# A change to a kernel

A Trainium2 kernel in raw Bass. Each change is traced through the code before it is run; then its result is given, and at the end why.

## The inputs

From the reference program:

~~~python
D_MODEL = 1024
BATCH = 1
SEQ = 256
DEPTH = 2
GRID_W = 64
CTX_LEN = 256
N_MIXERS = 2
D_FF = 4 * D_MODEL
N_MOD = 6
NORM_EPS = 1e-6
MLA_HEADS = 8
MLA_NOPE = 128
MLA_ROPE = 64
MLA_V = 128
MLA_Q_RANK = 384
MLA_KV_RANK = 256
ROPE_BASE = 10000.0
Q_BLOCK = 128
GLA_HEADS = 4
GLA_DK = D_MODEL // 2 // GLA_HEADS
GLA_DV = D_MODEL // GLA_HEADS
GLA_GATE_RANK = 16
GLA_TAU = 16.0
GLA_CHUNK = 64
D_FF_2 = 4 * D_MODEL
CONV_W = 3
ML_HEADS = 8
ML_DV = D_MODEL // ML_HEADS
ML_DQK = ML_DV // 2
ML_QK_COLS = 2 * ML_HEADS * ML_DQK
ML_QKV_COLS = ML_QK_COLS + ML_HEADS * ML_DV
ML_PROJ_COLS = ML_QKV_COLS + ML_HEADS * ML_DV
ML_CHUNK = 128
EPS = 1e-6
N_CONV_LAYERS = (DEPTH + N_MIXERS - 1) // N_MIXERS
N_MLSTM_LAYERS = DEPTH // N_MIXERS
_drawn_inputs = setup_inputs
def setup_inputs(seed=0):
    out = dict(first_inputs(seed))
    for name, value in second_inputs(seed + 1).items():
        if name != "x":
            out[name + "_2"] = value
    return out
def setup_inputs(seed=0):
    import zlib
    import numpy as np
    out = dict(_drawn_inputs(seed))
    spreads = {}
    factors = {'mla_g_q': 8.0,
     'mla_g_kv': 3.829,
     'gla_g_o': 46.477,
     'ml_norm_w_2': 50.682,
     'gla_b_gate': 3.088}
    for name, (base, spread) in spreads.items():
        noise = np.random.default_rng([zlib.crc32(name.encode()), seed]).standard_normal(out[name].shape)
        drawn = base * np.exp(spread * noise) if base else spread * noise
        out[name] = jnp.asarray(drawn.astype(out[name].dtype))
    for name, factor in factors.items():
        out[name] = (out[name] * factor).astype(out[name].dtype)
    return out
~~~

## The kernel

This version passes the check below. Parts that the changes do not touch are left out, as marked.

~~~python
import math
from contextlib import ExitStack
import numpy as np
import concourse.bass as bass
from concourse import mybir
F32 = mybir.dt.float32
F32R = mybir.dt.float32r
BF16 = mybir.dt.bfloat16
I32 = mybir.dt.int32
ALU = mybir.AluOpType
ACT = mybir.ActivationFunctionType
AX = mybir.AxisListType
D = 1024
# ... lines 14 to 22 left out
    at = [0]
    def add(name, a):
        full = np.zeros((128, a.shape[1]), np.float32)
# ... lines 26 to 56 left out
    half = 32
# ... lines 58 to 67 left out
class Table:
# ... lines 69 to 71 left out
    def put(self, key, mark):
        if self.counting:
            assert key not in self.value, key
            self.value[key] = mark
        assert self.value[key] == mark, key
    def __call__(self, *key):
        if self.counting and key not in self.value:
# ... lines 79 to 82 left out
        self.sem, self.at, self.n = sem, at, 0
    def up(self, *key, by=1):
        self.n += by
        if key:
            self.at.put(key, (self.sem, self.n))
        return self.sem, by
# ... lines 89 to 93 left out
    def wait_ge(self, sem, value):
        if value > self.seen.get(id(sem), 0):
            self.seen[id(sem)] = value
            self.e.wait_ge(sem, value)
class BankUse:
    def __init__(self, banks, key, b, n):
        self.banks, self.key, self.b, self.n = banks, key, b, n
# ... lines 101 to 105 left out
    def filled(self, part=0):
        return self.banks.full[self.b].up("full", part, *self.key)
    def full(self, part=0):
        return self.banks.at("full", part, *self.key)
# ... lines 110 to 115 left out
        self.aps, self.full, self.empty, self.at = aps, full, empty, at
# ... lines 117 to 121 left out
    def take(self, *key):
        b = self.queue.pop(0)
        n = self.uses[b]
        self.uses[b] += 1
        if self.at.counting:
            assert key not in self.place, key
            self.place[key] = (b, n)
        assert self.place[key] == (b, n)
        return BankUse(self, key, b, n)
# ... lines 131 to 133 left out
    def of(self, *key):
        b, n = self.place.get(key, (0, 0)) if self.at.counting else self.place[key]
        return BankUse(self, key, b, n)
class Ring:
    def __init__(self, bufs, at):
        self.bufs, self.at = bufs, at
# ... lines 140 to 144 left out
    def take(self, *key):
        i = self.n % len(self.bufs)
        self.n += 1
        self.place[key] = i
        self.order.append(key)
        return self.bufs[i]
# ... lines 151 to 156 left out
    def of(self, *key):
        return self.bufs[self.place.get(key, 0) if self.at.counting else self.place[key]]
# ... lines 159 to 161 left out
    def then_inc(self, sem, by=1):
        return self
    def wait_ge(self, sem, value):
        return self
    def dma_start(self, *a, **k):
        return self
# ... lines 168 to 171 left out
    def activation(self, *a, **k):
        return self
    def tensor_tensor(self, *a, **k):
        return self
    def tensor_scalar(self, *a, **k):
        return self
# ... lines 178 to 195 left out
def ada_units():
    units = []
    for li, part in ADA_ORDER:
        types = (1,) if (li in (1, 3) and part > 1) else (0, 1)
        if part == 0:
            units.append(((li, 0), ("none",), ("rows", li)))
        for ch in range(2):
            for kk in range(4):
                end = None
                if kk == 3:
                    end = ("finish", li, part, ch, types, ch == 1)
                elif part == 0 and ch == 0 and kk == 1:
                    end = ("columns", li)
# ... lines 209 to 211 left out
CHUNK = {(0, 1, 1): 0}
# ... lines 213 to 215 left out
class Walk:
    def __init__(self, n_blocks, split, unit, close):
        self.n_blocks, self.split, self.unit, self.close = n_blocks, split, unit, close
        self.at = self.cut = 0
        self.units = list(UNITS)
        self.open, self.done, self.closing = set(), set(), []
        self.lag, self.rate, self.credit = 3, 0.0, 0.0
        self.quiet = ()
        self.low_by_pool = False
    def step(self):
        key, unit, end = self.units.pop(0)
        self.unit(unit)
# ... lines 228 to 234 stand in the diff
            _, key, end = self.closing.pop(0)
            self.close(end)
            if end[0] == "finish" and end[5]:
# ... lines 238 to 245 left out
        if self.at in self.quiet:
# ... lines 247 to 259 left out
        for key in keys:
# ... lines 261 to 267 left out
    def cut_next(self, pool=False):
        if self.cut < self.n_blocks:
            self.split(self.cut, pool)
            self.cut += 1
    def take(self):
        n = self.at
        while self.cut < min(n + NSPL, self.n_blocks):
            self.cut_next(self.low_by_pool)
        self.at += 1
        self.pump()
        return n
# ... lines 279 to 301 left out
        for kk in range(0, D, 256):
# ... lines 303 to 335 left out
class Kern:
    def __init__(self, nc, A, out, ctx):
        self.A, self.out = A, out
        self.at = at = Table()
        self.ctx, self.nc = ctx, nc
        self.signals = []
        def sig(name):
            self.signals.append(Signal(ctx.enter_context(nc.semaphore(name)), at))
            return self.signals[-1]
        def sem(name):
            return ctx.enter_context(nc.semaphore(name))
        aps = [ctx.enter_context(nc.psum_tensor(f"bank{i}", [128, 512], F32)) for i in range(8)]
        self.banks = Banks(aps, [sig(f"bank_full{i}") for i in range(8)], [sem(f"bank_empty{i}") for i in range(8)], at)
        self.blocks = list(weight_stream(A))
        self.ident_in, self.ones_in, self.c_in = sig("ident_in"), sig("ones_in"), sig("c_in")
        self.x_in = [sig(f"x_in{t}") for t in range(4)]
        self.ctx2_in = sig("ctx2_in")
        self.raw_in = [sig(f"raw_in{i}") for i in range(NRAW)]
        self.pool_zero = sig("pool_zero")
        self.ada_early = [sig(f"ada_early{i}") for i in range(NADA)]
        self.ada_in = [sig(f"ada_in{i}") for i in range(NADA)]
        self.rows_in = sig("rows_in")
        self.mla_in, self.gla_in, self.gla_in2 = sig("mla_consts_in"), sig("gla_consts_in"), sig("gla_gate_in")
        self.conv_in, self.ml_in, self.ml_in2 = sig("conv_taps_in"), sig("mlstm_consts_in"), sig("mlstm_norm_in")
        self.out_done = sig("out_done")
# ... lines 361 to 366 stand in the diff
        self.y_gated, self.x_dve = sig("y_gated"), sig("x_dve")
        self.u_hi, self.u_sq, self.u_lo = sig("u_hi"), sig("u_sq"), sig("u_lo")
        self.act_own, self.dve_own, self.pool_own = sig("act_own"), sig("dve_own"), sig("pool_own")
        self.cq_scaled, self.cq_hi, self.o_hi, self.roped = sig("cq_scaled"), sig("cq_hi"), sig("o_hi"), sig("roped")
        self.score_max, self.p_exp, self.p_scaled = sig("score_max"), sig("p_exp"), sig("p_scaled")
        self.log_act, self.gate, self.decay, self.k_end = sig("log_act"), sig("gate"), sig("decay"), sig("k_end")
        self.qk_scaled, self.state, self.att = sig("qk_scaled"), sig("state"), sig("att")
# ... lines 374 to 378 left out
        self.zeroed, self.sigmoid = sig("zeroed"), sig("sigmoid")
        self.lay_out()
    def lay_out(self):
        nc, ctx, at = self.nc, self.ctx, self.at
        def sb(name, shape, dt=F32, stack=ctx):
            return stack.enter_context(nc.sbuf_tensor(name, shape, dt))
        self.X = sb("X", [128, 4, D])
# ... lines 386 to 400 stand in the diff
        self.minus_half = sb("minus_half", [128, 16])
        self.silu_t = self.Y[:, 3840:3936]
        self.bgc = sb("bgc", [128, 2, 80])
        self.mod = sb("mod", [128, 2, 4, 2, 8])
# ... lines 405 to 425 left out
        for li in range(4):
# ... lines 427 to 495 left out
        self.at.counting = False
    def cap(self, name):
        a, n = CONST_SLICES[name]
        return self.A["consts"][:, a:a + n]
# ... lines 500 to 521 left out
def pe_program(pe, k):
    w, ps, at = Waits(pe), k.banks, k.at
    HHL = (k.HH, k.HL)
# ... lines 525 to 534 left out
    def mm(o, st, mv, start=True, stop=True):
        return pe.matmul(o, st, mv, start=start, stop=stop, skip_group_check=True)
    def block_ready(n):
        w.wait_ge(*at("w hi", n))
        w.wait_ge(*at("w lo", n))
# ... lines 540 to 546 left out
    def close(c):
        if c[0] == "columns":
# ... lines 549 to 552 left out
            w.wait_ge(*at("ident"))
            pe.transpose(b[:, 0:48], k.gb[0:48, 0, 0:128], k.ident[0:48, 0:48])
            pe.transpose(b[:, 48:80], k.gb[0:32, 1, 0:128], k.ident[0:32, 0:32]).then_inc(*b.filled())
            ps.give(b)
        elif c[0] == "finish":
            li, part, ch, types = c[1:5]
            n = CHUNK[li, part, ch]
            w.wait_ge(*at("ada sum", n, 3))
            w.wait_ge(*at("ones"))
            if part in (2, 5):
# ... lines 563 to 579 stand in the diff
        for t in (hf * 2, hf * 2 + 1):
            for kp, b in zip(kps, bs):
                w.wait_ge(*b.before())
                w.wait_ge(*at("row", li, which, t, kp // 2))
                for j in range(2):
                    kk, c = kp * 2 + j, j * 256 + (t % 2) * 128
                    p = pe.transpose(b[:, c:c + 128], k.Y4[:, t, kk * 128:kk * 128 + 128], k.ident[:])
                if t % 2:
                    p.then_inc(*b.filled())
        return bs
    def hidden_ready(li, which):
        made = (0, 1) if which == 0 or LAYERS[li]["both"] else (1,)
        def ready(kt):
            for hf in made:
                w.wait_ge(*at("hidden", li, which, hf, kt // 2))
        return ready
    def proj_feat(key, nblocks, c0, c1, ready, first=0, late=None):
        for nb in range(first, first + nblocks):
            bs = [ps.take(*key, nb * 2), ps.take(*key, nb * 2 + 1)]
            for kk in range(2):
# ... lines 600 to 611 left out
                if kk == 0:
                    p.then_inc(*k.w_used.up("w used", n))
# ... lines 614 to 616 left out
    def proj_feat_halves(key, li, which, rest):
        slots = walk.take4(False)
        bs = [ps.take(*key, n) for n in range(4)]
        for hf in range(2):
            c = hf * 256
            for nb in range(2):
                for kk in range(2):
# ... lines 624 to 627 left out
                    for m in range(2):
                        b = bs[nb * 2 + m]
                        w.wait_ge(*b.before())
                        for q in range(4):
                            kt = kk * 4 + q
                            w.wait_ge(*at("hidden hi", li, which, hf, kt // 2))
# ... lines 634 to 640 left out
                    elif hf == 1:
                        p.then_inc(*k.w_used.up("w used", n))
# ... lines 643 to 645 left out
    def proj_tok_halves(key, tiles, li, which, rest):
        slots = walk.take4(False)
        bs = {t: ps.take(*key, 0, t) for t in tiles}
        for hf in range(len(tiles) // 2):
            for kk in range(4):
# ... lines 651 to 653 left out
                for t in (hf * 2, hf * 2 + 1):
                    w.wait_ge(*bs[t].before())
                    for q in range(2):
                        kt = kk * 2 + q
                        w.wait_ge(*at("hidden", li, which, hf, kk))
# ... lines 659 to 662 left out
                if kk < 3 and t == tiles[-1]:
                    p.then_inc(*k.w_used.up("w used", slots[kk]))
        block_used_with(slots[3], bs[tiles[-1]])
# ... lines 666 to 672 stand in the diff
            for kk in range(4):
                if kk in among:
                    among[kk]()
# ... lines 676 to 686 stand in the diff
                        p.then_inc(*bs[t].filled())
                if kk == 3:
                    block_used_with(n, bs[tiles[-1]])
                else:
                    p.then_inc(*k.w_used.up("w used", n))
            ps.give(*[bs[t] for t in tiles])
    def gate_proj(key, ready):
# ... lines 694 to 704 left out
    def proj_last(key, src, tiles, ready, off, among={}):
        H1, H2 = src
        li, part = key[1:]
        proj_tok(key, src, tiles, ready, nhs=(0,), off=off, among=among)
# ... lines 709 to 739 left out
        key, nxt = ("y", li, part), NEXT[li, part]
# ... lines 741 to 743 left out
        nli, which, both = nxt
# ... lines 745 to 754 left out
    def mlp(li):
        tiles = layer_tiles(li)
        c0, N = tiles[0] * 128, len(tiles) * 128
        UH, UL = k.U[li]
        ready = hidden_ready(li, 1)
        if N == 256:
            rest()
        for q in range(4):
# ... lines 763 to 765 left out
            elif q == 0:
                proj_feat(("u", li, q), 4, c0, c0 + N, lambda kt: w.wait_ge(*at("hidden hi", li, 1, 1, kt // 2)),
                          late=lambda kt: at("hidden", li, 1, 1, kt // 2))
            else:
                proj_feat(("u", li, q), 4, c0, c0 + N, ready)
            def u_ready(kt, q=q):
                w.wait_ge(*at("u lo", li, q, kt))
            if q < 3:
                proj_tok(("y", li, 5 if q == 3 else (5, q)), (UH, UL), tiles, u_ready, off=tiles[0])
            else:
# ... lines 776 to 782 stand in the diff
            w.wait_ge(*b.before())
            for t in range(4):
                if f == 5:
                    w.wait_ge(*ps.of("ckv", 0, t).is_empty())
                else:
                    w.wait_ge(*at("cq scaled", 0 if f < 3 else 1, t))
                p = pe.transpose(b[0:wd, t * 128:t * 128 + 128], k.CQ[:, t, f * 128:f * 128 + wd], k.ident[:])
            p.then_inc(*b.filled())
            ps.give(b)
        def rope(key, x, x_in):
# ... lines 793 to 795 left out
            mm(b[0:64, 0:256], k.rot, x[:, 256:512]).then_inc(*b.filled())
# ... lines 797 to 898 left out
    def gla():
        ready = hidden_ready(1, 0)
# ... lines 901 to 1018 left out
        def gated(fp):
# ... lines 1020 to 1037 left out
    def conv():
        ready = hidden_ready(2, 0)
# ... lines 1040 to 1056 left out
    def mlstm():
        ready = hidden_ready(3, 0)
# ... lines 1059 to 1235 left out
        for kk in range(4):
# ... lines 1237 to 1248 left out
    def columns(ch, part):
# ... lines 1250 to 1273 left out
    def last_columns():
# ... lines 1275 to 1279 left out
    for li in range(4):
# ... lines 1281 to 1290 left out
def act_program(act, k):
    w, ps, at = Waits(act), k.banks, k.at
    own = k.act_own
    def split(n, pool):
        m = math.prod(k.size(n))
        w.wait_ge(*at("raw", NDIRECT + n))
        if n >= NSPL:
            w.wait_ge(*at("w used", n - NSPL))
# ... lines 1299 to 1306 stand in the diff
        n = 1
        for d in src.shape[1:]:
            n *= d
        w.wait_ge(*junk_free[0])
        act.activation(k.junk[:, 0:n], src, ACT.Square, accum_out=dst).then_inc(*done.up())
# ... lines 1312 to 1314 left out
        for half in range(2):
# ... lines 1316 to 1318 left out
    def prep(li, which, t, x):
        for half in range(2):
            w.wait_ge(*x[half])
            sum_of_squares(k.X[:, t, half * 512:half * 512 + 512], k.xsq[:, t, half:half + 1], k.sq_sum)
        at.put(("x sq", li, which, t), k.sq_sum.last())
    def make(li, which, hf, kps=range(4)):
        pi = 2 * which
        for kp in kps:
            b = ps.of("h", li, which, hf, kp)
            t1 = k.ta.take("h", li, which, hf, kp)
            w.wait_ge(*b.full())
            w.wait_ge(*k.ta.before())
            for part in (pi + which, pi + which + 1):
                w.wait_ge(*(at("mod", li, part) if li + which else at("mod half", part, kp // 2)))
            for j in range(2):
                kk = kp * 2 + j
                a = act.activation(t1[:, j * 256:j * 256 + 256], b[:, j * 256:j * 256 + 256], ACT.Identity,
                                   scale=k.mod[:, li % 2, pi + 1, hf, kk:kk + 1], bias=k.mod[:, li % 2, pi, hf, kk:kk + 1])
            a.then_inc(*b.emptied())
# ... lines 1338 to 1359 left out
    def proj_tok(tiles, out, nhs=(0, 1), among={}):
        for nh in nhs:
            for kk in range(4):
                if kk in among:
                    among[kk]()
                walk.take()
            if 4 in among:
                among[4]()
            for t in tiles:
                out(nh, t)
    def proj_last(li, part, tiles):
        proj_tok(tiles, y_out(li, part), nhs=(0,))
# ... lines 1372 to 1375 left out
    def y_out(li, part):
        def out(nh, t):
            b = ps.of("y", li, part, nh, t)
            w.wait_ge(*(b.full() if part == 2 else b.is_empty()))
            src = b[:, :] if part == 2 else k.Y4[:, t, nh * 512:nh * 512 + 512]
# ... lines 1381 to 1431 left out
        tiles = layer_tiles(li)
# ... lines 1433 to 1545 left out
    def gla():
        def k_out(nh, t):
            if t % 2 == 0:
# ... lines 1549 to 1551 left out
                act.activation(dst, b[:, :], ACT.Copy).then_inc(*b.emptied())
        def v_out(nh, t):
            if t % 2 == 0:
# ... lines 1555 to 1557 left out
                act.activation(dst, b[:, :], ACT.Copy).then_inc(*b.emptied())
        def log_gates(ts):
# ... lines 1560 to 1564 left out
                w.wait_ge(*own.last())
                act.activation(g, g, ACT.Exp, scale=-1.0).then_inc(*own.up())
            w.wait_ge(*own.last())
            w.wait_ge(*at("ones"))
            for r, t in steps:
                g = k.gx[:, r, t, :]
                act.activation(g, g, ACT.Ln, bias=k.ones[:, 0:1]).then_inc(*k.log_act.up("log act", r, t))
        def q_out(n):
            b = ps.of("gq", n)
            w.wait_ge(*b.full())
            act.activation(k.gqT[:, n, :], b[:, 0:256], ACT.Copy, scale=128.0 ** -0.5).then_inc(*b.emptied())
        proj_tok_halves([0, 1, 2, 3], k_out, rest)
        walk.take()
        proj_tok([0, 1, 2, 3], v_out, nhs=(0,))
        log_gates((0, 1))
        proj_tok([0, 1, 2, 3], v_out, nhs=(1,))
# ... lines 1581 to 1588 left out
        def decays(n):
# ... lines 1590 to 1593 left out
            if n == 0:
                w.wait_ge(*at("k end ctx", 1, 1))
# ... lines 1596 to 1603 left out
            if n >= 2:
                w.wait_ge(*at("k end used", n - 2))
# ... lines 1606 to 1638 left out
        def gated(fp):
# ... lines 1640 to 1642 left out
        walk.low_by_pool = True
# ... lines 1644 to 1650 left out
        walk.low_by_pool = False
        proj_last(1, 2, [2, 3])
    def conv():
        def c_out(n):
# ... lines 1655 to 1658 left out
            if g:
                w.wait_ge(*at("conv lo", n - 2))
            act.activation(k.cv[i][:], b[:, :], ACT.Copy).then_inc(*b.emptied())
        def b_out(n):
            w.wait_ge(*at("conv gated", n))
            act.activation(k.BH[:, n, :], k.cv[n % 2][:], ACT.Copy).then_inc(*k.conv_hi.up("conv hi", n))
# ... lines 1665 to 1674 left out
    def mlstm():
        def k_out(nh, t):
            if t % 2 == 0:
                b = ps.of("mk", nh, t)
                w.wait_ge(*b.full())
                act.activation(k.mKC[:, t, :], b[:, :], ACT.Copy).then_inc(*b.emptied())
        def v_out(nh, t):
            if t % 2 == 0:
# ... lines 1683 to 1685 left out
                act.activation(dst, b[:, :].rearrange("p (h n) -> p h n", h=4), ACT.Copy).then_inc(*b.emptied())
        proj_tok_halves([0, 1], k_out, rest)
        walk.take()
        def gates():
            fv = k.mgt[:, :, :, 8:16]
            w.wait_ge(*ps.of("mg").is_empty())
            act.activation(k.mfa[:], fv, ACT.Abs).then_inc(*own.up())
            w.wait_ge(*own.last())
            act.activation(k.mfa[:], k.mfa[:], ACT.Exp, scale=-1.0).then_inc(*own.up())
            w.wait_ge(*own.last())
            w.wait_ge(*at("ones"))
            act.activation(k.mfa[:], k.mfa[:], ACT.Ln, bias=k.ones[:, 0:1]).then_inc(*own.up("forget log"))
        def rows(r):
            AA, WK, WI, EM = k.mrw[:, 1, :], k.mrw[:, 2, :], k.mrw[:, 0, :], k.mrw[:, 1, :]
            w.wait_ge(*at("row neg max", r))
            if r:
                w.wait_ge(*ps.of("mcols", 0).full())
            act.activation(WK, AA, ACT.Exp, bias=k.msm[:, r, 1:2]).then_inc(*k.row_act.up("row wk", r))
            w.wait_ge(*at("row max", r))
            act.activation(WI, k.mM[0:8, r, :], ACT.Exp, scale=-1.0, bias=k.msm[:, r, 2:3])
            w.wait_ge(*at("row em", r))
            act.activation(EM, EM, ACT.Exp, scale=-1.0).then_inc(*k.row_act.up("rows exp", r))
        def q_out(n):
# ... lines 1709 to 1712 left out
            act.activation(k.mqT[64:128, 2 * n + 1, :], b[64:128, 0:256], ACT.Copy, scale=0.125).then_inc(*b.emptied())
        def nothing(n):
            pass
        def state(r, g2):
            b = ps.of("mC", r, g2)
            w.wait_ge(*b.full())
            act.activation(k.mC[:, r, g2 * 2:g2 * 2 + 2, :], b[:, 0:258].rearrange("p (h n) -> p h n", h=2),
                           ACT.Copy).then_inc(*b.emptied())
        proj_tok([0, 1, 2, 3], v_out, nhs=(0,), among={2: gates, 4: lambda: rows(0)})
        proj_feat(1, q_out)
        rows(1)
        proj_tok([0, 1, 2, 3], v_out, nhs=(1,), among={4: lambda: state(0, 0)})
# ... lines 1725 to 1759 left out
        def gated_high(fp):
            w.wait_ge(*at("mlstm z", fp))
            act.activation(k.mOH[:, fp * 2:fp * 2 + 2, :], k.mzt[fp % 2][:, :].rearrange("p (k n) -> p k n", k=2),
                           ACT.Copy).then_inc(*k.o_hi2.up("mlstm o hi", fp))
        walk.low_by_pool = True
# ... lines 1765 to 1785 left out
        walk.low_by_pool = False
# ... lines 1787 to 1790 left out
    def direct_out(ch, part):
        b = ps.of("direct", ch, part)
        w.wait_ge(*b.full())
# ... lines 1794 to 1807 stand in the diff
    walk.allow((0, 3), (0, 4), (0, 2))
    mixers = (mla, gla, conv, mlstm)
    for li in range(4):
# ... lines 1811 to 1821 left out
def dve_program(dve, k):
    w, ps, at = Waits(dve), k.banks, k.at
    own = k.dve_own
    def split(n, pool):
# ... lines 1826 to 1829 left out
        w.wait_ge(*at("w hi", n))
        dve.tensor_tensor(k.wl[n % NSPL][:, 0:m], k.raw[(NDIRECT + n) % NRAW][:, 0:m], k.wh[n % NSPL][:, 0:m].bitcast(F32),
                          ALU.subtract).then_inc(*k.w_lo.up("w lo", n))
    added = {}
    def unit(u):
        if u[0] != "add":
            return
        li, part, ch, kk, types = u[1:]
        n = CHUNK[li, part, ch]
        m = n * 4 + kk
        w.wait_ge(*at("ada in", m))
        for q in range(2):
            for ty in types:
# ... lines 1843 to 1845 left out
                if kk == 0 and q == 0:
                    w.wait_ge(*at("silu"))
                    if n >= 2:
                        w.wait_ge(*at("acc used", n - 2))
                    i = dve.tensor_scalar(o, k.ada[m % NADA][:, q, :], cc, None, ALU.mult)
                else:
                    w.wait_ge(*added[ty])
                    i = dve.scalar_tensor_tensor(out=o, in0=k.ada[m % NADA][:, q, :], scalar=cc, in1=o, op0=ALU.mult, op1=ALU.add)
                if q == 1 and ty == types[-1]:
                    i.then_inc(*k.ada_sum.up("ada sum", n, kk))
# ... lines 1856 to 1859 left out
    def columns_out(li, part, b, at_col, cols, types):
# ... lines 1861 to 1865 left out
        for i, ty in enumerate(types):
# ... lines 1867 to 1873 left out
                w.wait_ge(*own.last())
            if part in (1, 4):
                dve.scalar_tensor_tensor(out=o, in0=o, scalar=1.0, in1=k.bgc[:, li % 2, g0:g0 + 4], op0=ALU.add,
# ... lines 1877 to 1883 stand in the diff
        elif c[0] == "finish":
            li, part, ch, types, last = c[1:]
            if part in (2, 5):
                for ty in types:
                    b = ps.of("gate", li, part, ch, ty)
                    o = k.G[:, ty, ch * 512:ch * 512 + 512]
                    w.wait_ge(*b.full())
                    w.wait_ge(*at("gate in", li, part, ch))
                    dve.tensor_tensor(o, b[:, :], k.gb[:, 0, :], ALU.add).then_inc(*b.emptied())
                    w.wait_ge(*b.is_empty())
                    dve.scalar_tensor_tensor(out=o, in0=o, scalar=32.0, in1=k.gb[:, 1, :], op0=ALU.mult,
# ... lines 1895 to 1901 stand in the diff
                elif last:
                    at.put(("mod", li, part), done)
    walk = Walk(len(k.blocks), split, unit, close)
    def mean(dst, parts, *key):
        dve.tensor_scalar(dst, parts[:, 0:1], parts[:, 1:2], D * EPS, ALU.add, ALU.add).then_inc(*k.mean_in.up("mean", *key))
    def prep(li, which, t, by_act=False):
        w.wait_ge(*at("x sq", li, which, t))
        mean(k.st[:, t, 2:3], k.xsq[:, t, :], "x", li, which, t)
        if by_act:
            return
        w.wait_ge(*at("rstd", "x", li, which, t))
        for half in range(2):
            c = half * 512
            dve.tensor_scalar(k.Y4[:, t, c:c + 512], k.X[:, t, c:c + 512], k.st[:, t, 3:4], 32.0, ALU.mult,
                              ALU.mult).then_inc(*k.row_made.up("row", li, which, t, half))
    def make(li, which, hf, kps=range(4)):
        for kp in kps:
            b = ps.of("h", li, which, hf, kp)
            t3 = k.ta.of("h", li, which, hf, kp)[:, :].rearrange("p (k n) -> p k n", k=2)
            oh = k.HH[:, kp * 2:kp * 2 + 2, hf * 256:hf * 256 + 256]
            ol = k.HL[:, kp * 2:kp * 2 + 2, hf * 256:hf * 256 + 256]
            w.wait_ge(*b.is_empty())
            dve.tensor_copy(oh, t3).then_inc(*k.hidden_hi.up("hidden hi", li, which, hf, kp))
            w.wait_ge(*k.hidden_hi.last())
            dve.tensor_tensor(ol, t3, oh.bitcast(F32), ALU.subtract).then_inc(*k.hidden.up("hidden", li, which, hf, kp))
            k.ta.free_after(("h", li, which, hf, kp), ("hidden", li, which, hf, kp))
    def gated(li, part, t):
# ... lines 1929 to 1932 left out
    def residual(li, part, t):
        w.wait_ge(*at("rstd", "y", li, part, t))
        for half in range(2):
            w.wait_ge(*at("gated", li, part, half, t))
# ... lines 1937 to 1961 left out
    def proj_tok(tiles, out, nhs=(0, 1), among={}):
        for nh in nhs:
            for kk in range(4):
                if kk in among:
                    among[kk]()
                walk.take()
            if 4 in among:
                among[4]()
            for t in tiles:
                out(nh, t)
    def proj_last(li, part, tiles):
        proj_tok(tiles, y_out(li, part), nhs=(0,))
# ... lines 1974 to 2016 left out
    def transition(li, part, allowed):
# ... lines 2018 to 2046 left out
            tile_done(li, part, 3)
            return
        gated(li, part, 2)
# ... lines 2050 to 2062 stand in the diff
            nli, which, allowed = pending.pop()
            make(nli, which, 1)
            walk.allow(*allowed)
    def mlp(li):
        tiles = layer_tiles(li)
# ... lines 2068 to 2071 left out
        for q in range(4):
            def u_out(n, q=q):
                t2 = k.tp.of("u", li, q, n)
                w.wait_ge(*at("u hi", li, q, n))
                dve.tensor_tensor(UL[:, n, 0:N], t2[:, 0:N], UH[:, n, 0:N].bitcast(F32),
                                  ALU.subtract).then_inc(*k.u_lo.up("u lo", li, q, n))
# ... lines 2078 to 2087 left out
    def mla():
# ... lines 2089 to 2091 left out
        def mean_square(j, n):
            w.wait_ge(*at("cq sq", j))
            dve.tensor_scalar(k.st_cq[:, j, 1, :], k.st_cq[:, j, 0, :], 1.0 / n, EPS, ALU.mult,
                              ALU.add).then_inc(*k.mean_in.up("mean", "cq", j))
        def normed(j, c0, n):
            w.wait_ge(*at("rstd", "cq", j))
# ... lines 2098 to 2110 left out
        proj_tok([0, 1, 2, 3], nothing, nhs=(0,))
        mean_square(0, 384)
        normed(0, 0, 384)
        proj_tok([0, 1, 2, 3], nothing, nhs=(0,))
# ... lines 2115 to 2190 left out
    def gla():
# ... lines 2192 to 2216 left out
        proj_tok([0, 1, 2, 3], v_out, nhs=(0,))
# ... lines 2218 to 2220 left out
        proj_tok([0, 1, 2, 3], v_out, nhs=(1,))
# ... lines 2222 to 2305 left out
        def gated(fp):
# ... lines 2307 to 2322 left out
        walk.low_by_pool = True
# ... lines 2324 to 2330 left out
        walk.low_by_pool = False
# ... lines 2332 to 2385 left out
    def mlstm():
# ... lines 2387 to 2467 left out
        proj_tok([0, 1, 2, 3], v_out, nhs=(0,), among={2: gates, 4: lambda: rows(0)})
# ... lines 2469 to 2475 left out
        proj_tok([0, 1, 2, 3], v_out, nhs=(1,), among={4: second_keys})
# ... lines 2477 to 2534 left out
        def gated(fp):
# ... lines 2536 to 2548 left out
        def gated_low(fp):
            z = k.mzt[fp % 2]
            w.wait_ge(*at("mlstm o hi", fp))
            dve.tensor_tensor(k.mOL[:, fp * 2:fp * 2 + 2, :], z[:, :].rearrange("p (k n) -> p k n", k=2),
                              k.mOH[:, fp * 2:fp * 2 + 2, :].bitcast(F32), ALU.subtract).then_inc(*k.o_lo2.up("mlstm o lo", fp))
        walk.low_by_pool = True
# ... lines 2555 to 2580 left out
        gated(2)
        means(3)
        gated_low(2)
        normed(3)
        gated(3)
        gated_low(3)
        walk.low_by_pool = False
        proj_last(3, 2, [2, 3])
    b = ps.of("silu")
    w.wait_ge(*at("silu exp"))
    dve.tensor_scalar(k.silu_t[:, 32:64], k.silu_t[:, 0:32], 1.0, None, ALU.add).then_inc(*own.up())
    w.wait_ge(*own.last())
    dve.reciprocal(k.silu_t[:, 64:96], k.silu_t[:, 32:64]).then_inc(*own.up())
    w.wait_ge(*own.last())
    dve.tensor_tensor(k.sc[:].rearrange("p a k -> p (a k)"), b[:, 0:32], k.silu_t[:, 64:96], ALU.mult).then_inc(*b.emptied())
    at.put(("silu",), b.is_empty())
    def direct_out(ch, part):
        b = ps.of("dcol", ch, part)
        bv = b[:, 0:8].rearrange("p (m t) -> p t m", t=2)
        at.put(("mod half", part, ch), columns_out(0, part, b, ch * 4, [bv[:, ty, :] for ty in range(2)], (0, 1)))
    unit(("add", 0, 1, 1, 0, (0, 1)))
    prep(0, 0, 0)
    unit(("add", 0, 1, 1, 1, (0, 1)))
    prep(0, 0, 1)
    close(("columns", 0))
    b = ps.of("gcol")
# ... lines 2607 to 2624 stand in the diff
    mixers = (mla, gla, conv, mlstm)
    for li in range(4):
        walk.enter(li, 0)
# ... lines 2628 to 2637 left out
def pool_program(pool, k):
    w, ps, at, A = Waits(pool), k.banks, k.at, k.A
    own = k.pool_own
# ... lines 2641 to 2643 left out
    def split(n, here):
# ... lines 2645 to 2648 left out
        w.wait_ge(*at("w hi", n))
        pool.tensor_tensor(k.wl[n % NSPL][:, 0:m], k.raw[(NDIRECT + n) % NRAW][:, 0:m], k.wh[n % NSPL][:, 0:m].bitcast(F32),
                           ALU.subtract).then_inc(*k.w_lo_pool.up("w lo", n))
    def load(li, part, ch, kk):
        m = CHUNK[li, part, ch] * 4 + kk
        c0 = part * D + ch * 512
        src = layer(li, "w")[kk * 256:kk * 256 + 256, c0:c0 + 512].rearrange("(k p) n -> p k n", p=128)
        if m >= NADA:
            w.wait_ge(*at("ada sum", (m - NADA) // 4, (m - NADA) % 4))
        pool.dma_start(k.ada[m % NADA][:], src).then_inc(*k.ada_in[m % NADA].up("ada in", m, by=16))
    def unit(u):
        if u[0] != "add":
            return
        li, part, ch, kk, types = u[1:]
# ... lines 2663 to 2679 left out
    def gate_in(li, part, ch):
# ... lines 2681 to 2687 left out
        src = layer(li, "g")[gi][ch * 512:ch * 512 + 512].partition_broadcast(128)
        pool.dma_start(k.gb[:, 1, :], src).then_inc(*k.rows_in.up("gate in", li, part, ch, by=16))
        gb_used[:] = [("gate rows", li, part, ch)]
    walk = Walk(len(k.blocks), split, unit, close)
    def takes(n):
        for _ in range(n):
# ... lines 2694 to 2697 left out
        for _ in range(3):
# ... lines 2699 to 2709 left out
    def prep(li, which, t, by_act=False):
        power(t, 2, "x", li, which, t)
        if by_act:
            w.wait_ge(*at("rstd", "x", li, which, t))
            pool.tensor_scalar(k.st[:, t, 3:4], k.st[:, t, 3:4], 32.0, None, ALU.mult).then_inc(*k.rstd_in.up("root 32", li, which, t))
# ... lines 2715 to 2735 left out
        for _ in range(3):
# ... lines 2737 to 2787 left out
        walk.low_by_pool = True
# ... lines 2789 to 2791 left out
        walk.low_by_pool = False
# ... lines 2793 to 2797 left out
    def mlstm():
        halves(rest)
        w.wait_ge(*ps.of("mk", 0, 1).full())
        pool.dma_start(k.msk[:].rearrange("p a b n -> p (a b n)"), k.cap("mmask")).then_inc(*k.ml_in.up(by=16))
        w.wait_ge(*at("gated", 2, 5, 1, 1))
# ... lines 2803 to 2809 left out
        pool.dma_start(k.sel[0:8].rearrange("p a n -> p (a n)"), k.cap("sel")[0:8, :]).then_inc(*k.ml_in.up(by=16))
# ... lines 2811 to 2826 left out
        walk.low_by_pool = True
# ... lines 2828 to 2832 left out
                walk.take()
        walk.take()
        gate(3)
        root(3)
        walk.low_by_pool = False
        proj_last(3, 2)
    pool.dma_start(k.ones[:], k.cap("ones")).then_inc(*k.ones_in.up("ones", by=16))
    pool.memset(k.minus_half[:], -0.5).then_inc(*own.up())
    w.wait_ge(*own.last())
    close(("rows", 0))
    pool.memset(k.krT[64:128, :], 0.0)
    pool.memset(k.qr[0][64:128, :], 0.0)
    pool.memset(k.qr[1][64:128, :], 0.0).then_inc(*k.pool_zero.up("rope rows"))
    w.wait_ge(*at("rope rows"))
    pool.dma_start(k.cs[:, 0, :], k.cap("cos")[0:64, :]).then_inc(*k.mla_in.up(by=16))
    pool.dma_start(k.cs[:, 1, :], k.cap("sin")[0:64, :]).then_inc(*k.mla_in.up(by=16))
    pool.dma_start(k.grow[0:3, :], A["mla_g_q"][0].rearrange("(r p) -> r p", p=128)).then_inc(*k.mla_in.up(by=16))
    pool.dma_start(k.grow[3:5, :], A["mla_g_kv"][0].rearrange("(r p) -> r p", p=128)).then_inc(*k.mla_in.up("mla gains", by=16))
# ... lines 2851 to 2858 stand in the diff
        walk.enter(li, 0)
        mixers[li]()
        transition(li, 2, [(li, 5)])
# ... lines 2862 to 2871 left out
def sp_program(sp, k):
    w, at, A = Waits(sp), k.at, k.A
    sp.dma_start(k.ident[:], k.cap("ident")).then_inc(*k.ident_in.up("ident", by=16))
    for i, name in enumerate(("c_ctx", "c", "c_ctx_2", "c_2")):
        sp.dma_start(k.crow[:, i, :], A[name]).then_inc(*k.c_in.up(by=16))
# ... lines 2877 to 2879 left out
    def direct(j):
        if j >= NRAW:
            w.wait_ge(*at("direct used", j - NRAW))
        sp.dma_start(k.raw[j % NRAW][:].rearrange("p (k n) -> p k n", k=2),
                     ada_block(j % 4, (j // 4 % 2) * D + (j // 8) * 512)).then_inc(*k.raw_in[j % NRAW].up("raw", j, by=16))
    def added(kk):
        if kk >= NADA:
            w.wait_ge(*at("ada sum", 0, kk - NADA))
        sp.dma_start(k.ada[kk % NADA][:], ada_block(kk, D + 512)).then_inc(*k.ada_early[kk % NADA].up("ada in", kk, by=16))
    def stream(t):
        x = A["ctx"] if t < 2 else A["x"]
        sp.dma_start(k.X[:, t, :], x[(t % 2) * 128:(t % 2) * 128 + 128, :]).then_inc(*k.x_in[t].up("x0", t, by=16))
# ... lines 2892 to 2920 left out
        to = k.raw[j % NRAW][:, 0:a * c].rearrange("p (a n) -> p a n", a=a)
# ... lines 2922 to 2927 left out
        for half in range(2):
# ... lines 2929 to 2932 left out
def build(nc, A, out):
    with ExitStack() as ctx:
# ... lines 2935 to 2943 left out
        def _(e):
            sp_program(e, k)
        @block.gpsimd
        def _(e):
            pool_program(e, k)
        @block.scalar
        def _(e):
            act_program(e, k)
        @block.vector
        def _(e):
            dve_program(e, k)
        @block.tensor
        def _(e):
# ... lines 2957 to 2983 left out
~~~

## The check

Each version is built for the chip and then run in the instruction-level simulator with its race detector on. The run must end, and the outputs must be finite and agree with the reference within bounds. A version can fail by a data race, a semaphore race, a deadlock, NaN or inf, wrong values, a read of memory that it has not written, or a refusal by the build. The simulator fills memory that was never written with NaN and refuses most reads of bytes that still belong to an earlier tile.

## Change 1, to the kernel above

~~~diff
--- before.py
+++ after.py
@@ -228,7 +228,13 @@
         for c in self.closing:
             c[0] -= 1
         self.flush(0)
-        if end is not None:
+        if end is not None and end[0] == "finish" and end[2] not in (2, 5) and len(end[4]) == 2:
+            self.closing.append([self.lag, key, end[:4] + ((0,), False)])
+            self.closing.append([self.lag + 1, key, end[:4] + ((1,), end[5])])
+        elif end is not None:
+            if end[0] == "finish" and end[2] in (2, 5):
+                self.closing.append([1, key, ("leading",) + end[1:5] + (False,)])
+                self.closing.append([2, key, ("low",) + end[1:5] + (False,)])
             self.closing.append([self.lag, key, end])
     def flush(self, limit):
         while self.closing and self.closing[0][0] <= limit:
@@ -361,6 +367,7 @@
         self.w_hi, self.w_lo, self.w_lo_pool, self.w_used = sig("w_hi"), sig("w_lo"), sig("w_lo_pool"), sig("w_used")
         self.silu, self.direct_used = sig("silu"), sig("direct_used")
         self.ada_sum, self.bias_cols, self.mod_done, self.gate_rows = sig("ada_sum"), sig("bias_cols"), sig("mod_done"), sig("gate_rows")
+        self.sum_hi, self.sum_lo = sig("sum_hi"), sig("sum_lo")
         self.mean_in, self.rstd_in = sig("mean_in"), sig("rstd_in")
         self.sq_sum, self.row_made, self.row_by_act = sig("sq_sum"), sig("row_made"), sig("row_by_act")
         self.hidden_hi, self.hidden = sig("hidden_hi"), sig("hidden")
@@ -386,15 +393,22 @@
         self.HH, self.HL = sb("HH", [128, 8, 512], F32R), sb("HL", [128, 8, 512], F32R)
         self.Y = sb("Y", [128, 4224])
         self.Y4 = self.Y[:, 0:4096].rearrange("p (t n) -> p t n", t=4)
-        self.G = sb("G", [128, 2, D])
+        with ExitStack() as s1:
+            self.G = sb("G", [128, 2, D], F32, s1)
+        self.Gh = sb("Gh", [128, 2, D], F32R)
         self.raw = [sb(f"raw{i}", [128, 1024]) for i in range(NRAW)]
         self.wh = [sb(f"wh{i}", [128, 1024], F32R) for i in range(NSPL)]
         self.wl = [sb(f"wl{i}", [128, 1024], F32R) for i in range(NSPL)]
         self.ada = [sb(f"ada{i}", [128, 2, 512]) for i in range(NADA)]
-        self.acc = sb("acc", [128, 2, 2, 512])
+        with ExitStack() as s1:
+            self.acc = sb("acc", [128, 2, 2, 512], F32, s1)
+        self.accl = sb("accl", [128, 2, 2, 512], F32R)
         self.gb = sb("gb", [128, 2, 512])
         self.drow = [[self.G[0:2, ch, part * 512:part * 512 + 512] for part in range(2)] for ch in range(2)]
-        self.ident, self.ones = sb("ident", [128, 128]), sb("ones", [128, 128])
+        self.ident = sb("ident", [128, 128])
+        with ExitStack() as s1:
+            self.ones = sb("ones", [128, 128], F32, s1)
+        self.ones_r = sb("ones_r", [128, 128], F32R)
         self.ta = Ring([sb(f"ta{i}", [128, 512]) for i in range(2)], at)
         self.tp = Ring([sb(f"tp{i}", [128, 512]) for i in range(2)], at)
         self.sc = sb("sc", [128, 4, 8])
@@ -563,17 +577,21 @@
                 for ty in types:
                     b = ps.take("gate", li, part, ch, ty)
                     w.wait_ge(*b.before())
-                    mm(b[:, :], k.ones[:], k.acc[:, n % 2, ty, :]).then_inc(*b.filled())
+                    w.wait_ge(*at("sum hi", n, ty))
+                    mm(b[:, :], k.ones_r[:], k.Gh[:, ty, ch * 512:ch * 512 + 512], True, False)
+                    w.wait_ge(*at("sum lo", n, ty))
+                    mm(b[:, :], k.ones_r[:], k.accl[:, n % 2, ty, :], False, True).then_inc(*b.filled())
                     ps.give(b)
             else:
-                b = ps.take("mod", li, part, ch)
+                b = ps.take("mod", li, part, ch, types[0])
                 w.wait_ge(*b.before())
                 for i, ty in enumerate(types):
                     for m in range(4):
                         p = mm(b[:, i * 4 + m:i * 4 + m + 1], k.acc[:, n % 2, ty, m * 128:m * 128 + 128], k.ones[:, 0:1])
                 p.then_inc(*b.filled())
                 ps.give(b)
-            at.put(("acc used", n), b.full())
+            if types[-1] == 1:
+                at.put(("acc used", n), b.full())
     walk = Walk(len(k.blocks), split, unit, close)
     def make(li, which, hf, kps=range(4)):
         bs = [ps.take("h", li, which, hf, kp) for kp in kps]
@@ -666,7 +684,7 @@
         walk.cut_next()
         walk.cut_next()
         ps.give(*[bs[t] for t in tiles])
-    def proj_tok(key, src, tiles, ready, nhs=(0, 1), width=512, off=0, among={}):
+    def proj_tok(key, src, tiles, ready, nhs=(0, 1), width=512, off=0, among={}, ready_tile=None):
         H1, H2 = src
         for nh in nhs:
             bs = {t: ps.take(*key, nh, t) for t in tiles}
@@ -676,11 +694,16 @@
                 n = walk.take()
                 wh, wl = block_ready(n)
                 for t in tiles:
+                    if (kk, t) in among:
+                        among[kk, t]()
                     w.wait_ge(*bs[t].before())
                     o = (t - off) * 128
                     for q in range(2):
                         kt = kk * 2 + q
-                        ready(kt)
+                        if ready_tile is not None:
+                            ready_tile(kt, t)
+                        else:
+                            ready(kt)
                         p = mm3(bs[t][:, 0:width], (H1[:, kt, o:o + 128], H2[:, kt, o:o + 128]),
                                 (wh[:, q, 0:width], wl[:, q, 0:width]), kt == 0, kt == 7)
                     if kk == 3:
@@ -776,7 +799,8 @@
                 proj_last(("y", li, 5), (UH, UL), tiles, u_ready, tiles[0])
     def mla(last_columns):
         ready = hidden_ready(0, 0)
-        proj_tok(("cq",), HHL, [0, 1, 2, 3], ready, nhs=(0,), width=384, among={2: last_columns})
+        proj_tok(("cq",), HHL, [0, 1, 2, 3], ready, nhs=(0,), width=384, among={(1, 2): last_columns},
+                 ready_tile=lambda kt, t: w.wait_ge(*at("hidden", 0, 0, t // 2, kt // 2)))
         def turned(f):
             wd = 128 if f < 5 else 64
             b = ps.take("cqT", f)
@@ -1299,8 +1323,25 @@
         act.activation(k.wh[n % NSPL][:, 0:m], k.raw[(NDIRECT + n) % NRAW][:, 0:m], ACT.Copy).then_inc(*k.w_hi.up("w hi", n))
     def unit(u):
         pass
+    gate_before = {}
     def close(c):
-        pass
+        if c[0] == "leading":
+            li, part, ch, types = c[1:5]
+            n = CHUNK[li, part, ch]
+            if not gate_before:
+                w.wait_ge(*at("ones"))
+                act.activation(k.ones_r[:], k.ones[:], ACT.Copy).then_inc(*k.sum_hi.up("ones rounded"))
+            w.wait_ge(*at("ada sum", n, 3))
+            for ty in types:
+                if (ch, ty) in gate_before:
+                    for t in range(2):
+                        w.wait_ge(*at("gated", *gate_before[ch, ty], ch, ty * 2 + t))
+                else:
+                    for half in range(2 if ch == 0 else 1):
+                        w.wait_ge(*ps.of("dcol", ch, half).full())
+                gate_before[ch, ty] = li, part
+                act.activation(k.Gh[:, ty, ch * 512:ch * 512 + 512], k.acc[:, n % 2, ty, :],
+                               ACT.Copy).then_inc(*k.sum_hi.up("sum hi", n, ty))
     walk = Walk(len(k.blocks), split, unit, close)
     junk_free = [(None, 0)]
     def sum_of_squares(src, dst, done):
@@ -1794,14 +1835,16 @@
         act.activation(k.drow[ch][part], b[0:2, :], ACT.Copy).then_inc(*b.emptied())
     prep(0, 0, 0, [at("x0", 0)] * 2)
     direct_out(0, 0)
-    for t in range(1, 3):
+    prep(0, 0, 1, [at("x0", 1)] * 2)
+    direct_out(0, 1)
+    for t in range(2, 4):
         prep(0, 0, t, [at("x0", t)] * 2)
-    direct_out(0, 1)
-    prep(0, 0, 3, [at("x0", 3)] * 2)
-    for hf in range(2):
-        make(0, 0, hf, range(0, 2))
+    make(0, 0, 0, range(0, 2))
+    walk.cut_next()
+    make(0, 0, 1, range(0, 2))
     walk.cut_next()
     direct_out(1, 0)
+    walk.cut_next()
     walk.cut_next()
     make(0, 0, 0, range(2, 4))
     make(0, 0, 1, range(2, 4))
@@ -1877,7 +1920,15 @@
                                          op1=ALU.mult).then_inc(*k.mod_done.up())
         return k.mod_done.last() if part in (1, 4) else b.is_empty()
     def close(c):
-        if c[0] == "columns":
+        if c[0] == "low":
+            n, ch, types = CHUNK[c[1:4]], c[3], c[4]
+            for ty in types:
+                o = k.acc[:, n % 2, ty, :]
+                w.wait_ge(*at("ada sum", n, 3))
+                w.wait_ge(*at("sum hi", n, ty))
+                dve.tensor_tensor(k.accl[:, n % 2, ty, :], o, k.G[:, ty, ch * 512:ch * 512 + 512],
+                                  ALU.subtract).then_inc(*k.sum_lo.up("sum lo", n, ty))
+        elif c[0] == "columns":
             b = ps.of("cols", c[1])
             w.wait_ge(*b.full())
             dve.tensor_copy(k.bgc[:, c[1] % 2, :], b[:, 0:80]).then_inc(*b.emptied())
@@ -1895,7 +1946,7 @@
                                              op1=ALU.mult).then_inc(*k.gate_rows.up())
                 at.put(("gate rows", li, part, ch), k.gate_rows.last())
             else:
-                b = ps.of("mod", li, part, ch)
+                b = ps.of("mod", li, part, ch, types[0])
                 done = columns_out(li, part, b, ch * 4, [b[:, i * 4:i * 4 + 4] for i in range(2)], types)
                 if li == 0 and part < 2:
                     at.put(("mod half", part, ch), done)
@@ -2050,13 +2101,16 @@
         residual(li, part, 2)
         walk.cut_next()
         prep(nli, which, 2)
+        if not which:
+            walk.cut_next()
         walk.ensure((nli, 3 * which), (nli, 3 * which + 1))
         y_out(li, part)(1, 3)
         gated(li, part, 3)
         residual(li, part, 3)
         walk.cut_next()
         prep(nli, which, 3)
-        walk.cut_next()
+        if which:
+            walk.cut_next()
         pending.append((nli, which, allowed))
     def rest():
         while pending:
@@ -2607,18 +2661,19 @@
     w.wait_ge(*b.full())
     dve.tensor_copy(k.gcol[:], b[:, 0:5]).then_inc(*b.emptied())
     direct_out(0, 0)
-    prep(0, 0, 2)
     direct_out(0, 1)
-    prep(0, 0, 3)
+    for t in range(2, 4):
+        prep(0, 0, t)
     make(0, 0, 0, range(0, 2))
     unit(("add", 0, 1, 1, 2, (0, 1)))
-    make(0, 0, 1, range(0, 1))
     walk.cut_next()
-    make(0, 0, 1, range(1, 2))
+    make(0, 0, 1, range(0, 2))
     walk.cut_next()
     unit(("add", 0, 1, 1, 3, (0, 1)))
+    walk.cut_next()
     direct_out(1, 0)
     close(("finish", 0, 1, 1, (0, 1), False))
+    walk.cut_next()
     make(0, 0, 0, range(2, 4))
     make(0, 0, 1, range(2, 4))
     walk.allow((0, 3), (0, 4), (0, 2))
@@ -2851,8 +2906,8 @@
     for t in range(4):
         prep(0, 0, t)
     w.wait_ge(*at("raw", NDIRECT))
-    walk.cut_next()
-    walk.cut_next()
+    for _ in range(4):
+        walk.cut_next()
     walk.allow((0, 3), (0, 4), (0, 2))
     mixers = (mla, gla, conv, mlstm)
     for li in range(4):
~~~

### Trace

**Step 1. Hunks in order.**
- `Walk.step`: a two-type "mod" finish becomes two closings; a gate finish gains "leading" (lag 1) and "low" (lag 2).
- Two signals, `sum_hi` and `sum_lo`.
- Layout: `Gh`, `accl`, `ones_r` (F32R) are placed after `G`, `acc`, `ones` leave a short stack.
- PE close: the gate sum becomes two F32R matmuls, the "mod" bank key gains `types[0]`, and "acc used" is put only when the types end in 1.
- PE `proj_tok`: `among` by `(kk, t)`, and `ready_tile`; `mla` uses both.
- ACT close "leading" writes `ones_r` and `Gh`; DVE close "low" writes `accl`; DVE finish uses the new key.
- ACT and DVE prologues reordered, with four early cuts; DVE transition moves one cut; Pool makes four cuts.

**Step 2. Tuples.** An end is `("finish", li, part, ch, types, last)`. `end[:4] + ((0,), False)` and `end[:4] + ((1,), end[5])` keep that form. "leading" is `("leading", li, part, ch, types, False)`, and `c[1:5]` unpacks it. DVE's `CHUNK[c[1:4]]` is `(li, part, ch)`, with `c[3]` = ch and `c[4]` = types. PE's visible branches skip the new names. Pool's close is left out.

With lag 3 the gate list is [1, 2, 3], so the head pops on successive steps: ACT copy, DVE subtract, PE sum. A flush of everything keeps that order too.

**Step 3. Are two closings of one "mod" chunk consistent?** For types (0,), PE takes `("mod", li, part, ch, 0)` and fills columns 0 to 3; DVE asks for the same key. For (1,) the key ends in 1 and i is 0 on both sides. Chunk (0,1,1) stays one closing, with key ending in 0 and types (0,1), and DVE uses that key.

Would `at.put(("mod half", ...))` happen twice? It needs li 0 and part below 2, which the prologue makes by direct calls. `("mod", li, part)` is put only under `last`, so once. Its mark can be the second bank's emptied count; type 0's write is an earlier DVE instruction, and VectorE is strict FIFO in the Trainium skill's PSUM page. Where `columns_out` increments the bank is left out.

**Step 4. Is `acc` reused too early?** "acc used" n is now the type 1 bank's full count. PE issues type 0 first, and the TensorE page has matmuls completing in program order, so that count covers both. Let chunk n end at step s: PE closes type 0 at s+3 and type 1 at s+4. Chunk n+2 starts no earlier than s+5, where DVE waits. No cycle follows.

**Step 5. Gate data path.** `acc` is complete at `"ada sum", n, 3`. ACT waits for it and writes `Gh[:, ty, ch*512:...]`, raising `sum_hi`. DVE waits for "sum hi" and writes `accl = acc - G`, with G reading the rounded bits through the shared bytes. Output and in0 coincide element for element, with no offset overlap. PE waits for "sum hi", runs start=True stop=False, waits for "sum lo", then accumulates with start=False and fills the bank. DVE's finish overwrites G only after `b.full()`, so both matmuls have read. The two parts reconstruct the sum, and the ones round exactly. Both operands are SBUF F32R written by an engine as F32R; 512 columns fit a bank.

**Step 6. Is the old content of `Gh` still in use?** On the first use `drow[ch][part]` is `G[0:2, ch, part*512:...]`. `Gh[:, 1, 0:512]` therefore overlaps `drow[1][0]`, while the ch 0 leading waits only on dcol (0,0) and (0,1). That looks like a missed wait for dcol (1,0). ACT earlier ran `make(0, 0, 0, range(2, 4))`, which waits on "mod half" (0,1); DVE puts that in `direct_out(1, 0)`, after dcol (1,0) is full. PE's read is thus ordered before the write.

On later uses ACT waits `"gated", *gate_before[ch, ty], ch, ty*2+t`, the order of indices `residual` uses. Types (1,) in layers 1 and 3 touch only tiles 2 and 3.

**Step 7. Can `ones_r` race with PE's reads of `k.ones`?** ACT overwrites the same bytes after waiting only for "ones" (the DMA). PE reads `k.ones[:, 0:1]` in "mod" closings. For (0,1,1), ACT's `make` waits on "mod half" (1,1), which follows that read. After the rewrite, PE meets "sum hi" in its first gate close; "ones rounded" precedes it on the same signal, so later reads are ordered.

What of "mod" closings before the first gate? `ADA_ORDER` is left out; (0,3) and (0,4) may come first. Then PE reads at s+4 and ACT writes at s+5. When ACT takes block n it has split block n+NSPL-1, waiting for "w used" n-1, which PE raises after its own take n-1 and that take's pump. Steps in different takes are ordered; two steps in one pump would not be. The rate is left out, so a residue of doubt remains here.

**Step 8. Prologue cycles.** ACT: direct (0,0), (0,1), then hf 0 kp 0-1, cut 0, hf 1 kp 0-1, cut 1, direct (1,0), cuts 2 and 3, kp 2-3. DVE: hf 0, add, cut 0, hf 1, cut 1, add, cut 2, direct (1,0), finish, cut 3. Cut 2 on DVE needs ACT past direct (1,0), which waits for PE's direct bank. The old order cut block 1 after that bank while PE needed block 1 before `last_columns`, so PE fills that bank before mla.

PE at kk 1, t 2 has needed blocks 0 and 1, hf 0 kp 0-1, and hf 1 kp 0: all made before DVE can block in `direct_out(1, 0)`. `last_columns` then frees DVE and ACT. DVE's rows 2 and 3 moved behind direct (0,1); row 3 was already behind it, and PE's `make` needs rows 2 and 3 together, so dcol (0,1) cannot wait on row 2.

**Step 9. `ready_tile`.** Tile t reads columns t*128 onward, inside half t//2, and kt lies in kp = kt//2. The waits cover tiles 0 (kt 0), 2 (kt 3) and 3 (kt 7). Int keys in `among` still work for the other callers.

**Step 10. Remaining.** The DVE transition still cuts three times; for which 0 the second now follows prep 2 and the third residual 3. It waits on ACT's "w hi" earlier than before; ACT's transition is left out, so a cycle is not excluded. Space does not grow if the freed bytes are reused, as the subtraction needs.

**Step 11. Weighing.** No certain fault was found. The riskiest new access is ACT's in-place write of `ones_r`, ordered by "mod half" (1,1) before and "sum hi" after, and by "w used" between takes. Next come the moved cuts in the transition, whose ACT side is unseen. A pass is the forecast, with a race as the likeliest alternative.

Verdict before the run: it passes the check (chance of passing: 70 in 100).

### Result

The version read memory that it had not written, or went out of bounds.

~~~text
RuntimeError: Attempt to read data for sbuf tensor G (id: 10) accessed memory that's potentially conflicting with
  - Gh (line 391, 
~~~

## Trying a fix

The message says bytes were read under the name `G` while they belong to `Gh`; line 391 belongs to `Gh`, which `sb` creates there. Change 1 places `Gh` on the bytes that `G` released. ACT's "leading" writes them as `Gh`, then DVE's "low" reads them as `k.G[:, ty, ch * 512:ch * 512 + 512]` before any new write of `G`. Step 5 took that alias as legal. The repair must read the same bits through `Gh`, as `k.wh` is read through `.bitcast(F32)`.

The same slip stands at `ones`: after `ones_r` is written, "mod" sums and ACT biases still read `k.ones`. Making `ones` an F32 view of `ones_r`, rounded at ACT's start, covers left-out readers too and needs no extra bytes.

~~~diff
--- before.py
+++ after.py
@@ -408,6 +408,7 @@
         self.ident = sb("ident", [128, 128])
         with ExitStack() as s1:
-            self.ones = sb("ones", [128, 128], F32, s1)
+            self.ones_raw = sb("ones", [128, 128], F32, s1)
         self.ones_r = sb("ones_r", [128, 128], F32R)
+        self.ones = self.ones_r[:].bitcast(F32)
         self.ta = Ring([sb(f"ta{i}", [128, 512]) for i in range(2)], at)
         self.tp = Ring([sb(f"tp{i}", [128, 512]) for i in range(2)], at)
@@ -1325,11 +1326,10 @@
         pass
     gate_before = {}
+    w.wait_ge(*at("ones raw"))
+    act.activation(k.ones_r[:], k.ones_raw[:], ACT.Copy).then_inc(*k.sum_hi.up("ones"))
     def close(c):
         if c[0] == "leading":
             li, part, ch, types = c[1:5]
             n = CHUNK[li, part, ch]
-            if not gate_before:
-                w.wait_ge(*at("ones"))
-                act.activation(k.ones_r[:], k.ones[:], ACT.Copy).then_inc(*k.sum_hi.up("ones rounded"))
             w.wait_ge(*at("ada sum", n, 3))
             for ty in types:
@@ -1927,5 +1927,5 @@
                 w.wait_ge(*at("ada sum", n, 3))
                 w.wait_ge(*at("sum hi", n, ty))
-                dve.tensor_tensor(k.accl[:, n % 2, ty, :], o, k.G[:, ty, ch * 512:ch * 512 + 512],
+                dve.tensor_tensor(k.accl[:, n % 2, ty, :], o, k.Gh[:, ty, ch * 512:ch * 512 + 512].bitcast(F32),
                                   ALU.subtract).then_inc(*k.sum_lo.up("sum lo", n, ty))
         elif c[0] == "columns":
@@ -2892,5 +2892,5 @@
         walk.low_by_pool = False
         proj_last(3, 2)
-    pool.dma_start(k.ones[:], k.cap("ones")).then_inc(*k.ones_in.up("ones", by=16))
+    pool.dma_start(k.ones_raw[:], k.cap("ones")).then_inc(*k.ones_in.up("ones raw", by=16))
     pool.memset(k.minus_half[:], -0.5).then_inc(*own.up())
     w.wait_ge(*own.last())
~~~

Each read of the rounded bytes now goes through the tensor that wrote them, and "finish" rewrites `G` before reading it again. The key "ones" is now raised by ACT after its copy, so every waiter on it sees the rounded ones, and ACT waits only for Pool's early DMA. No bytes are added. What remains is a left-out reader of `ones` with no wait of its own, the `acc` and `accl` alias, and the transition's moved cuts. Chance of passing: 71 in 100.

The patched version passed the check.

The passing run confirms the cause at `G`: the subtraction now reads `k.Gh`, with the same waits. That hunk changes only the name through which the bytes are read, so, if the two tensors start at the same address, it quiets the check at `G` and leaves the work of the program as it was. Its `ones` hunks were not tested alone, so they are not proven necessary, and that left-out readers of `ones` exist was a guess. They add order: all waiters on "ones" now also wait for ACT's copy, which holds ACT's start until Pool's DMA lands. The patched version was not run on a chip.

## Why change 1 failed

The deciding rule is the check's: most reads of bytes through one tensor are refused while they belong to another that was written over them. Semaphores order accesses but do not change the name that owns the bytes. A later read as `G` is accepted because DVE's finish first rewrites `o` as `G`. Before the change `G` had bytes of its own.

A chip has no tensor names. With equal start addresses, which the equal sizes make likely, the same rounded bits reach the same subtraction after the same wait. Only the checker objects there.

The trace in hindsight. Step 5 went wrong at "with G reading the rounded bits through the shared bytes": it checked order and assumed that a read may use either name. Step 10 leaned on the same sharing, "as the subtraction needs". The check's own text, set beside the two allocations and the operand `k.G`, shows the refusal.

Step 7 treated `ones` only as a race. Reads of `k.ones` after ACT writes `k.ones_r` would likely be refused too; the first refusal ended the run before that could show. In the patched version ACT rounds the ones at its start and raises "ones" after that copy, so the step's doubt about two steps in one pump, which concerned a late copy, falls away. Step 11 forecast a pass and named a race as the likeliest alternative; the run ended in neither, but in a refused read.

To carry over. Where a change allocates one tensor over another's freed bytes, list for each read which of the two names was written last; under this checker most reads through the other name are refused even when a semaphore orders them, while a bitcast of the last-written tensor passed.
